# Timing of the gate stores and of the activation and gate reloads on the sync queue, in the dense expert phase

A Trainium2 kernel in raw Bass, reviewed for correctness before it was run.

## The reference

~~~python
import jax, jax.numpy as jnp
from jax import lax
import numpy as np
D_MODEL = 1024
BATCH = 1
SEQ = 512
DEPTH = 2
N_MIXERS = 2
NORM_EPS = 1e-6
MLA_HEADS = 8
MLA_Q_LORA = 384
MLA_KV_LORA = 256
MLA_NOPE = 128
MLA_ROPE = 64
MLA_V = 128
ROPE_THETA = 10000.0
ATTN_QBLOCK = 128
HG_HEADS = 8
HG_DK = D_MODEL // HG_HEADS
HG_DV = D_MODEL // HG_HEADS
HG_CHUNK = 64
PEER_HEADS = 8
PEER_NKEYS = 128
PEER_EXPERTS = PEER_NKEYS * PEER_NKEYS
PEER_QDIM = 256
PEER_HALF = PEER_QDIM // 2
PEER_TOPK = 16
PEER_TBLOCK = 128
kernel_name = 'hybrid_mla_hgrn2_peer'
def _rmsnorm(x, g):
    xf = x.astype(jnp.float32)
    y = xf * lax.rsqrt(jnp.mean(xf * xf, axis=-1, keepdims=True) + NORM_EPS)
    return (y * g.astype(jnp.float32)).astype(x.dtype)
def _rope_tables(positions):
    inv = ROPE_THETA ** (-jnp.arange(0, MLA_ROPE, 2, dtype=jnp.float32) / MLA_ROPE)
    ang = positions.astype(jnp.float32)[..., None] * inv
    return jnp.cos(ang), jnp.sin(ang)
def _rope(x, cos, sin):
    x1, x2 = jnp.split(x.astype(jnp.float32), 2, axis=-1)
    return jnp.concatenate([x1 * cos - x2 * sin, x2 * cos + x1 * sin], axis=-1).astype(x.dtype)
def _mla(h, cos, sin, w_in, q_norm, w_q_up, kv_norm, w_kv_up, w_out):
    B, S, _ = h.shape
    z = h @ w_in
    c_q = z[..., :MLA_Q_LORA]
    c_kv = z[..., MLA_Q_LORA:MLA_Q_LORA + MLA_KV_LORA]
    k_rope = _rope(z[..., MLA_Q_LORA + MLA_KV_LORA:], cos, sin)
    q = (_rmsnorm(c_q, q_norm) @ w_q_up).reshape(B, S, MLA_HEADS, MLA_NOPE + MLA_ROPE)
    q_nope = q[..., :MLA_NOPE]
    q_rope = _rope(q[..., MLA_NOPE:], cos[:, :, None], sin[:, :, None])
    kv = (_rmsnorm(c_kv, kv_norm) @ w_kv_up).reshape(B, S, MLA_HEADS, MLA_NOPE + MLA_V)
    k_nope = kv[..., :MLA_NOPE]
    v = kv[..., MLA_NOPE:]
    scale = (MLA_NOPE + MLA_ROPE) ** -0.5
    nb = S // ATTN_QBLOCK
    qn_b = (q_nope * scale).reshape(B, nb, ATTN_QBLOCK, MLA_HEADS, MLA_NOPE).swapaxes(0, 1)
    qr_b = (q_rope * scale).reshape(B, nb, ATTN_QBLOCK, MLA_HEADS, MLA_ROPE).swapaxes(0, 1)
    starts = jnp.arange(nb, dtype=jnp.int32) * ATTN_QBLOCK
    kpos = jnp.arange(S, dtype=jnp.int32)
    def block(args):
        qn, qr, start = args
        s = (jnp.einsum('bqhd,bkhd->bhqk', qn, k_nope)
             + jnp.einsum('bqhr,bkr->bhqk', qr, k_rope)).astype(jnp.float32)
        qpos = start + jnp.arange(ATTN_QBLOCK, dtype=jnp.int32)
        mask = kpos[None, :] <= qpos[:, None]
        s = jnp.where(mask, s, -jnp.inf)
        p = jax.nn.softmax(s, axis=-1).astype(v.dtype)
        return jnp.einsum('bhqk,bkhd->bqhd', p, v)
    o = lax.map(block, (qn_b, qr_b, starts))
    o = o.swapaxes(0, 1).reshape(B, S, MLA_HEADS * MLA_V)
    return o @ w_out
def _hgrn2(h, lb, w_in, out_norm, w_out):
    B, S, _ = h.shape
    F = HG_HEADS * HG_DK
    E = HG_HEADS * HG_DV
    z = h @ w_in
    q_pre = z[..., :F]
    f_pre = z[..., F:2 * F]
    i_in = z[..., 2 * F:2 * F + E]
    g_pre = z[..., 2 * F + E:]
    f = lb + (1.0 - lb) * jax.nn.sigmoid(f_pre.astype(jnp.float32))
    log_f = jnp.log(f)
    k = 1.0 - f
    q = jax.nn.silu(q_pre.astype(jnp.float32))
    v = i_in.astype(jnp.float32)
    nc = S // HG_CHUNK
    def chunks(t, d):
        return t.reshape(B, nc, HG_CHUNK, HG_HEADS, d).transpose(1, 0, 3, 2, 4)
    causal = jnp.tril(jnp.ones((HG_CHUNK, HG_CHUNK), dtype=bool))[:, :, None]
    def step(state, inp):
        qc, kc, vc, lfc = inp
        b = jnp.cumsum(lfc, axis=2)
        o_inter = jnp.einsum('bhtd,bhde->bhte', qc * jnp.exp(b), state)
        diff = b[:, :, :, None, :] - b[:, :, None, :, :]
        decay = jnp.where(causal, jnp.exp(jnp.where(causal, diff, 0.0)), 0.0)
        a = jnp.einsum('bhtd,bhsd,bhtsd->bhts', qc, kc, decay)
        o_intra = jnp.einsum('bhts,bhse->bhte', a, vc)
        b_last = b[:, :, -1:, :]
        state = (jnp.exp(b_last[:, :, 0, :])[..., None] * state
                 + jnp.einsum('bhsd,bhse->bhde', kc * jnp.exp(b_last - b), vc))
        return state, o_inter + o_intra
    state0 = jnp.zeros((B, HG_HEADS, HG_DK, HG_DV), jnp.float32)
    _, o = lax.scan(step, state0, (chunks(q, HG_DK), chunks(k, HG_DK), chunks(v, HG_DV), chunks(log_f, HG_DK)))
    o = o.transpose(1, 0, 3, 2, 4).reshape(B, S, HG_HEADS, HG_DV)
    o = o * lax.rsqrt(jnp.mean(o * o, axis=-1, keepdims=True) + NORM_EPS)
    o = o.reshape(B, S, E) * out_norm.astype(jnp.float32) * jax.nn.silu(g_pre.astype(jnp.float32))
    return o.astype(h.dtype) @ w_out
def _peer(h, w_q, sub_keys, u, v):
    B, S, D = h.shape
    xb = h.reshape(B * S // PEER_TBLOCK, PEER_TBLOCK, D)
    def block(xt):
        q = (xt @ w_q).reshape(PEER_TBLOCK, PEER_HEADS, 2, PEER_HALF)
        s = jnp.einsum('thpd,hpnd->thpn', q, sub_keys).astype(jnp.float32)
        s1, i1 = lax.top_k(s[:, :, 0], PEER_TOPK)
        s2, i2 = lax.top_k(s[:, :, 1], PEER_TOPK)
        cand = (s1[..., :, None] + s2[..., None, :]).reshape(PEER_TBLOCK, PEER_HEADS, PEER_TOPK * PEER_TOPK)
        cidx = (i1[..., :, None] * PEER_NKEYS + i2[..., None, :]).reshape(PEER_TBLOCK, PEER_HEADS, PEER_TOPK * PEER_TOPK)
        top, pos = lax.top_k(cand, PEER_TOPK)
        eidx = jnp.take_along_axis(cidx, pos, axis=-1)
        gates = jax.nn.softmax(top, axis=-1)
        act = jax.nn.gelu(jnp.einsum('td,thkd->thk', xt, u[eidx]).astype(jnp.float32), approximate=False)
        return jnp.einsum('thk,thkd->td', (gates * act).astype(xt.dtype), v[eidx])
    return lax.map(block, xb).reshape(B, S, D)
def setup_inputs(seed: int = 0) -> dict:
    key = jax.random.key(seed)
    ks = jax.random.split(key, 20)
    n_a = (DEPTH + N_MIXERS - 1) // N_MIXERS
    n_b = DEPTH // N_MIXERS
    F = HG_HEADS * HG_DK
    E = HG_HEADS * HG_DV
    def nrm(k, shape, scale):
        return jax.random.normal(k, shape, jnp.float32) * scale
    def gain(k, shape):
        return 1.0 + 0.02 * jax.random.normal(k, shape, jnp.float32)
    return {
        'x': nrm(ks[0], (BATCH, SEQ, D_MODEL), 1.0),
        'positions': jnp.broadcast_to(jnp.arange(SEQ, dtype=jnp.int32), (BATCH, SEQ)),
        'ln_mix': gain(ks[1], (DEPTH, D_MODEL)),
        'ln_ffn': gain(ks[2], (DEPTH, D_MODEL)),
        'ln_final': gain(ks[3], (D_MODEL,)),
        'mla_w_in': nrm(ks[4], (n_a, D_MODEL, MLA_Q_LORA + MLA_KV_LORA + MLA_ROPE), D_MODEL ** -0.5),
        'mla_q_norm': gain(ks[5], (n_a, MLA_Q_LORA)),
        'mla_w_q_up': nrm(ks[6], (n_a, MLA_Q_LORA, MLA_HEADS * (MLA_NOPE + MLA_ROPE)), MLA_Q_LORA ** -0.5),
        'mla_kv_norm': gain(ks[7], (n_a, MLA_KV_LORA)),
        'mla_w_kv_up': nrm(ks[8], (n_a, MLA_KV_LORA, MLA_HEADS * (MLA_NOPE + MLA_V)), MLA_KV_LORA ** -0.5),
        'mla_w_out': nrm(ks[9], (n_a, MLA_HEADS * MLA_V, D_MODEL), (MLA_HEADS * MLA_V) ** -0.5),
        'hg_w_in': nrm(ks[10], (n_b, D_MODEL, 2 * F + 2 * E), D_MODEL ** -0.5),
        'hg_lb': nrm(ks[11], (DEPTH, F), 0.5),
        'hg_out_norm': gain(ks[12], (n_b, E)),
        'hg_w_out': nrm(ks[13], (n_b, E, D_MODEL), E ** -0.5),
        'peer_w_q': nrm(ks[14], (DEPTH, D_MODEL, PEER_HEADS * PEER_QDIM), D_MODEL ** -0.5),
        'peer_sub_keys': nrm(ks[15], (DEPTH, PEER_HEADS, 2, PEER_NKEYS, PEER_HALF), PEER_HALF ** -0.5),
        'peer_u': nrm(ks[16], (DEPTH, PEER_EXPERTS, D_MODEL), D_MODEL ** -0.5),
        'peer_v': nrm(ks[17], (DEPTH, PEER_EXPERTS, D_MODEL), (PEER_HEADS * PEER_TOPK) ** -0.5),
    }
def reference(x, positions, ln_mix, ln_ffn, ln_final, mla_w_in, mla_q_norm, mla_w_q_up, mla_kv_norm,
              mla_w_kv_up, mla_w_out, hg_w_in, hg_lb, hg_out_norm, hg_w_out, peer_w_q, peer_sub_keys,
              peer_u, peer_v):
    cos, sin = _rope_tables(positions)
    p = jax.nn.softmax(hg_lb.astype(jnp.float32), axis=0)
    lb_all = jnp.cumsum(p, axis=0) - p[0:1]
    h = x
    for i in range(DEPTH):
        j = i // N_MIXERS
        hn = _rmsnorm(h, ln_mix[i])
        if i % N_MIXERS == 0:
            h = h + _mla(hn, cos, sin, mla_w_in[j], mla_q_norm[j], mla_w_q_up[j], mla_kv_norm[j],
                         mla_w_kv_up[j], mla_w_out[j])
        else:
            h = h + _hgrn2(hn, lb_all[i], hg_w_in[j], hg_out_norm[j], hg_w_out[j])
        h = h + _peer(_rmsnorm(h, ln_ffn[i]), peer_w_q[i], peer_sub_keys[i], peer_u[i], peer_v[i])
    return _rmsnorm(h, ln_final)
_drawn_inputs = setup_inputs
def setup_inputs(seed=0):
    import zlib
    import numpy as np
    out = dict(_drawn_inputs(seed))
    spreads = {}
    factors = {'ln_mix': 3.158,
     'ln_ffn': 41.147,
     'ln_final': 9.027,
     'mla_q_norm': 8.0,
     'mla_kv_norm': 8.0,
     'hg_out_norm': 18.052}
    for name, (base, spread) in spreads.items():
        noise = np.random.default_rng([zlib.crc32(name.encode()), seed]).standard_normal(out[name].shape)
        drawn = base * np.exp(spread * noise) if base else spread * noise
        out[name] = __import__('jax').numpy.asarray(drawn.astype(out[name].dtype))
    for name, factor in factors.items():
        out[name] = (out[name] * factor).astype(out[name].dtype)
    return out
~~~

## The kernel before

This version passed the check below.

Parts that the change does not touch are left out, as marked.

~~~python
from contextlib import ExitStack
import numpy as np
import concourse.bass as bass
from concourse import mybir
ALU = mybir.AluOpType
ACT = mybir.ActivationFunctionType
AX = mybir.AxisListType
F32 = mybir.dt.float32
F32R = mybir.dt.float32r
BF16 = mybir.dt.bfloat16
F16 = mybir.dt.float16
I32 = mybir.dt.int32
U32 = mybir.dt.uint32
P = 128
SEQ, DM = 512, 1024
TT = SEQ // P
KC = DM // P
HEADS = 8
EPS = 1e-6
Q_LORA, KV_LORA, NOPE, ROPE = 384, 256, 128, 64
QC, VC = Q_LORA // P, KV_LORA // P
ATT_SCALE = float(NOPE + ROPE) ** -0.5
THETA = 10000.0
NKEYS, TOPK = 128, 16
HK = HEADS * TOPK
AHEAD = 3
LEVELS = 7
STAIRS = 8 * TOPK + 8
LOWEST = -3.0e38
SMALLEST_F = 2.0 ** -63
INV_2PI = 1.0 / (2.0 * np.pi)
ROUNDER = 12582912.0
TWO_PI = [6.28125, 0.0019350051879882812]
TWO_PI.append(2.0 * np.pi - TWO_PI[0] - TWO_PI[1])
PI_BELOW = 3.1415925
RING = 4
APART = 2
AFTER_VALUES = (TT - 1, *range(TT - 1))
GF = 4
GG = NKEYS // GF
DENSE_T = TT - 1
D = DENSE_T * P
FAR = TT - 1
QUADS = D // 4
HALF_QUADS = 8
HALF_TOK = 4 * HALF_QUADS
HALVES = QUADS // HALF_QUADS
ROWS = 6
EARLY_ROWS = 4
FIRST_GATHER = 12
FIRST_DVE_LOW = 36
ROUTES_AT = 38
FIRST_QUAD, END_QUAD = 41, 118
FAR_STEPS = NKEYS - 6
STREAM = [("z", 7), ("q_up", 6), ("k_up", 2), ("v_up", 2), ("mla_out", 8),
          ("pq0", 16), ("u0", NKEYS), ("v0", NKEYS),
          ("hg_q", 8), ("hg_f", 8), ("hg_i", 8), ("hg_g", 8), ("hg_out", 8),
          ("pq1", 16), ("u1", NKEYS), ("v1", NKEYS)]
BASE, N_TILES = {}, 0
for _name, _n in STREAM:
    BASE[_name] = N_TILES
    N_TILES += _n
C_ID, C_ONE, C_IOTA, C_CAUSAL, C_INV, C_SGN, C_COLS = 0, 128, 256, 384, 512, 513, 514
G_NAMES = [("mix0", KC), ("ffn0", KC), ("mix1", KC), ("ffn1", KC), ("q", QC), ("kv", VC), ("out", KC),
           ("lb0", KC), ("lb1", KC)]
G_AT, G_COLS = {}, 0
for _name, _n in G_NAMES:
    G_AT[_name] = G_COLS
    G_COLS += _n
ARENA = 26304
M_LEVEL, M_IOTA, M_PAIR, M_COLS = SEQ, SEQ + 8 * P, SEQ + 9 * P, SEQ + 9 * P + 2 * TOPK
GATE_UNIT = 4096.0
def quads_before(tile):
    return QUADS * min(max(tile - FIRST_QUAD, 0), END_QUAD - FIRST_QUAD) // (END_QUAD - FIRST_QUAD)
def dots_before(tile):
    first = FIRST_DVE_LOW - RING + 1
    return HK * min(max(tile - first, 0), NKEYS - first) // (NKEYS - first)
def dots_done_by(count):
    return next(t for t in range(NKEYS) if dots_before(t + 1) >= count)
def low_by_dve(n):
    return any(BASE[f"u{k}"] + FIRST_DVE_LOW <= n < BASE[f"v{k}"] + NKEYS for k in range(2))
def adds_before(step):
    return min(HK * step // FAR_STEPS, HK)
def lows_before(n):
    return sum(not low_by_dve(k) for k in range(n)), sum(low_by_dve(k) for k in range(n))
class Banks:
    def __init__(self):
        self.bank, self.before, self.ready, self.frees = {}, {}, {}, {}
        self.signals = 0
        self.count = {"act": 0, "dve": 0, "exp": 0, "state": 0, "kd": 0, "sum": 0, "spread": 0, "gate": 0}
        self.turn, self.last = {}, {}
    def add(self, key, frees, tile=None, banks=tuple(range(8))):
        n = self.turn.get(banks, 0)
        self.turn[banks] = n + 1
        bank = self.bank[key] = banks[n % len(banks)]
        self.before[key] = self.last.get(bank)
        self.last[bank] = key
        if tile is None:
            self.signals += 1
            self.ready[key] = ("ps_ready", self.signals)
        else:
            self.ready[key] = ("tile_used", tile + 1)
        self.count[frees] += 1
        self.frees[key] = (frees, self.count[frees])
SPREAD_AT = {(5, 6): 0, (6, 3): 1, (6, 6): 2, (7, 3): 3}
ROOTS = [(0, 4), (4, 7), (7, 8)]
def gate_parts(h, p):
    n = 8 * h + p
    return (2, 1, 2, 1, 1, 1, 0, 0)[(n - 4) % 8] if 4 <= n < 8 * HEADS - 4 else 0
def gate_finished(n):
    return n // 8 if n % 8 == 5 else None
def recurrence():
    part = 0
    while part < KC:
        yield "gate", 0, part
        part += 1
    for n in range(8 * HEADS + 2):
        h, p = divmod(n, 8)
        if n < 8 * HEADS:
            if p == 1:
                yield "kd", h, 0
            yield "a", h, p
            if p == 3:
                yield "st", h, 0
            if (h, p) in SPREAD_AT:
                yield "spread", SPREAD_AT[h, p], 0
            for k in range(gate_parts(h, p)):
                yield "gate", part // KC, part % KC
                part += 1
        if n >= 2 and (n - 2) % 8 == 7:
            yield "values", (n - 2) // 8, 0
            yield "ho", (n - 2) // 8, 0
        if n % 8 == 0 and n >= 16:
            yield "hss", n // 8 - 2, 0
    yield "spread", 4, 0
    yield "project", 0, 0
    yield "hss", HEADS - 1, 0
    yield "spread", 5, 0
    yield "spread", 6, 0
    yield "project", 2, 0
    yield "spread", 7, 0
def plan():
    b = Banks()
    def norm(k):
        for c in range(KC):
            b.add(("xT", k, c), "dve")
    def eight(name, last_tile, frees, banks=tuple(range(8))):
        for n in range(8):
            b.add((name, n), frees, last_tile if n == 7 else None, banks)
    norm(0)
    for m in range(6):
        b.add(("z", m), "dve" if m >= 5 else "act", BASE["z"] + m)
    for n in range(2):
        b.add(("zss", n), "sum")
    b.add(("z", 6), "dve", BASE["z"] + 6)
    for m in range(16):
        end = 3 * m + 2
        b.add(("q_up", m), "act" if m < 8 else "dve", BASE["q_up"] + end // 8 if end % 8 == 7 else None)
    for m in range(8):
        end = 2 * m + 1
        b.add(("k_up", m), "act", BASE["k_up"] + end // 8 if end % 8 == 7 else None)
    eight("v_up", BASE["v_up"] + VC - 1, "act")
    for n in range(4 * HEADS + AHEAD + 1):
        if n < 4 * HEADS:
            b.add(("s", n), "exp", None, (0, 1, 2, 3))
        if AHEAD <= n < 4 * HEADS + AHEAD:
            b.add(("pT", n - AHEAD), "act", None, (4, 5))
        if n > AHEAD and (n - AHEAD) % 4 == 0:
            b.add(("o", (n - AHEAD) // 4 - 1), "dve", None, (6, 7))
    eight("mla_out", BASE["mla_out"] + 7, "dve")
    def peer(layer):
        norm(2 * layer + 1)
        for n in range(17):
            if n < 16:
                b.add((f"pq{layer}", n), "act", BASE[f"pq{layer}"] + n)
            if n >= 1:
                b.add((f"sc{layer}", n - 1), "act")
        for n in range(2 * DENSE_T):
            b.add((f"v{layer}", n), "dve", BASE[f"v{layer}"] + NKEYS - 1 if n == 2 * DENSE_T - 1 else None,
                  (4, 5, 6, 7, 0, 1))
    peer(0)
    norm(2)
    for n in range(8):
        b.add(("hg_q", n), "act", BASE["hg_q"] + n)
    for n in range(8):
        b.add(("hg_f", n), "act", BASE["hg_f"] + n)
    eight("hg_i", BASE["hg_i"] + 7, "act", (2, 3, 6, 0, 1, 4, 5, 7))
    for what, h, p in recurrence():
        if what == "a":
            b.add(("a", h, p), "dve", None, (0, 1))
        elif what == "gate":
            if p == 0:
                b.add(("hg_g", h), "gate", BASE["hg_g"] + h, (6,))
        elif what not in ("values", "project"):
            b.add((what, h), *{"spread": ("spread", None, (4,)), "kd": ("kd", None, (4,)), "st": ("state", None, (5,)),
                               "ho": ("act", None, (7,)), "hss": ("sum", None, (5,))}[what])
    eight("hg_out", BASE["hg_out"] + 7, "dve", (0, 1, 2, 3, 6, 7, 5, 4))
    peer(1)
    return b
def model(nc, x, pos, consts, masks, gains, fgain, frows, mla_t, hg_t, pq_t, keys_t, u_t, u_rows, v_t, out):
    jobs = plan()
    ctx = ExitStack()
    with ctx:
        def sb(name, shape, dt=F32):
            return ctx.enter_context(nc.sbuf_tensor(name, shape, dt))
        sems = {}
        def sem(name):
            if name not in sems:
                sems[name] = ctx.enter_context(nc.semaphore(name))
            return sems[name]
        acts_dram = nc.dram_tensor("acts_dram", [NKEYS, P, D], F32, kind="Internal").ap()
        gates_dram = nc.dram_tensor("gates_dram", [GG, P, HALVES, GF, HALF_TOK], F32, kind="Internal").ap()
        PS = ctx.enter_context(nc.psum_tensor("PS", [P, 8, 512], F32))
# ... lines 214 to 257 left out
        gate_st = cut(3072, 2, GG, GF, HALF_TOK)
        gate_ld = cut(3072, 2, HALVES, GF, HALF_TOK)
        cand = cut(3072, HEADS, STAIRS)
        hot = cut(4160, TOPK * HK // 2).bitcast(F16).rearrange("p (a n) -> p a n", a=TOPK)
# ... lines 262 to 292 left out
        e_all, diff, xx = cut(R0, 2, SEQ), cut(R0 + 1024, 2, SEQ), cut(R0 + 2048, 2, SEQ)
        kdec, kdT = cut(R0 + 3072, SEQ), cut(R0 + 3584, TT, P)
        a_sb = cut(R0 + 4096, 2, SEQ)
        state = cut(R0 + 5120, 3, P)
        lbt = cut(26272, 4, KC)
        mean_sq, root_sq, rstd = (cut(25984 + 32 * n, HEADS, TT) for n in range(3))
        spread_by = gb[:, 0:2, :].rearrange("p n (c t) -> p n c t", t=P)
        final_gain = cut(0, DM)
        final = cut(1024, TT, DM)
        ps_ready, tile_used = sem("ps_ready"), sem("tile_used")
        freed = {who: sem(f"{who}_freed") for who in ("act", "dve", "exp", "state", "kd", "sum", "spread", "gate")}
        hi_ready, pool_low, dve_low = sem("hi_ready"), sem("pool_low"), sem("dve_low")
        landed = [sem(f"landed{n}") for n in range(RING)]
        x_in = [sem(f"x_in{t}") for t in range(TT)]
        act_stored = [sem(f"act_stored{n}") for n in range(RING)]
        act_loaded = [sem(f"act_loaded{n}") for n in range(RING)]
        gate_stored = [sem(f"gate_stored{n}") for n in range(2)]
        gate_loaded = [sem(f"gate_loaded{n}") for n in range(2)]
        row_in = [sem(f"row_in{n}") for n in range(ROWS)]
        gelu_done = sem("gelu_done")
        gate_moved = sem("gate_moved")
        gates_made = sem("gates_made")
        onehots = sem("onehots")
        def tile_order(k):
            return AFTER_VALUES if k in (2, 4) else tuple(range(TT))
        def chunked(ap):
            return ap.rearrange("p (c t) -> p c t", t=P)
        def PSb(key):
            return PS[:, jobs.bank[key], :]
        def ready(eng, key):
            name, count = jobs.ready[key]
            eng.wait_ge(sem(name), count)
        def free(ins, key):
            return ins.then_inc(freed[jobs.frees[key][0]], 1)
        def was_freed(eng, key):
            frees, count = jobs.frees[key]
            eng.wait_ge(freed[frees], count)
        def wait_low(eng, n):
            by_pool, by_dve = lows_before(n)
            if low_by_dve(n):
                eng.wait_ge(dve_low, by_dve + 1)
            else:
                eng.wait_ge(pool_low, by_pool + 1)
        def row_landed(eng, layer, k):
            per_layer = len(range(k % ROWS, 2 * HK, ROWS))
            eng.wait_ge(row_in[k % ROWS], 16 * (per_layer * layer + k // ROWS + 1))
        def row_consumed(eng, layer, k):
            if k < HK:
                eng.wait_ge(sem("dotted"), HK * layer + k + 1)
            else:
                eng.wait_ge(sem("far_added"), HK * layer + k - HK + 1)
        def scaling(n):
            return PS[:, 2 + n % 2, :]
        def scaling_used(eng, n):
            if n >= 0 and n % 8 == 0:
                eng.wait_ge(sem("k_decayed"), n // 8 + 1)
            elif n >= 0:
                eng.wait_ge(sem("level_x"), n // 8 * LEVELS + n % 8)
        def product_at(ap, c):
            r, col = (c % RING % 2) * 4, D if c % RING < 2 else 0
            return ap[:, r:r + DENSE_T, col:col + P]
        u_at, v_at = u_rows, v_t.rearrange("l c p d -> (l c p) d")
        blocks = {
            "z": mla_t, "pq0": pq_t[0], "u0": u_t[0], "v0": v_t[0], "hg_q": hg_t, "pq1": pq_t[1],
            "u1": u_t[1], "v1": v_t[1],
        }
        block = ctx.enter_context(nc.Block())
        @block.sync
        def _(sp):
            def load_tile(n, src, slot):
                if n >= RING:
                    wait_low(sp, n - RING)
                sp.dma_start(w_raw[:, slot, :], src).then_inc(landed[slot], 16)
            def load_range(name, count, first=0):
                tiles = blocks[name]
                for k in range(first, first + count):
                    load_tile(BASE[name] + k, tiles[k], (BASE[name] + k) % RING)
            for t in range(TT):
                sp.dma_start(resid[:, t, :], x[t * P:(t + 1) * P, :]).then_inc(x_in[t], 16)
            sp.dma_start(gain[:, :], gains).then_inc(sem("gain_in"), 16)
            load_range("z", 2)
            sp.dma_start(const[:, P:C_COLS], consts[:, P:C_COLS]).then_inc(sem("const_in"), 16)
            sp.dma_start(posi, pos.partition_broadcast(P)).then_inc(sem("pos_in"), 16)
            load_range("z", 23, 2)
            sp.dma_start(mask_bits[:, :], masks).then_inc(sem("mask_in"), 16)
            def experts(layer):
                u, v = blocks[f"u{layer}"], blocks[f"v{layer}"]
                bu, bv = BASE[f"u{layer}"], BASE[f"v{layer}"]
                load_range(f"pq{layer}", RING)
                was_freed(sp, ("mla_out", 7) if layer == 0 else ("hg_out", 7))
                sp.dma_start(keysT, keys_t[layer]).then_inc(sem("keys_in"), 16)
                sp.dma_start(far_gain, frows[layer:layer + 1, :].partition_broadcast(P))\
                    .then_inc(sem("far_gain_in"), 16)
                load_range(f"pq{layer}", 16 - RING, RING)
                def store_act(c):
                    sp.wait_ge(gelu_done, NKEYS * layer + 4 + c + 1)
                    sp.dma_start(acts_dram[c], act_st[:, c % RING, :]).then_inc(act_stored[c % RING], 16)
                def store_gates(h):
                    sp.wait_ge(gate_moved, 4 + QUADS * layer + HALF_QUADS * (h + 1))
                    sp.dma_start(
                        gates_dram[:, :, h].rearrange("g p f t -> p g (f t)"),
                        gate_st[:, h % 2].rearrange("p g f t -> p g (f t)")).then_inc(gate_stored[h % 2], 16)
                def load_act(c):
                    sp.wait_ge(act_stored[c % RING], 16 * (NKEYS // RING * layer + c // RING + 1))
                    if c >= RING:
                        sp.wait_ge(sem("product_made"), NKEYS * layer + c - RING + 1)
                    sp.dma_start(act_ld[:, c % RING, :], acts_dram[c]).then_inc(act_loaded[c % RING], 16)
                def load_gates(g):
                    if g >= 2:
                        sp.wait_ge(sem("product_made"), NKEYS * layer + GF * (g - 1))
                    sp.dma_start(gate_ld[:, g % 2].rearrange("p h f t -> p (h f t)"),
                                 gates_dram[g].rearrange("p h f t -> p (h f t)")).then_inc(gate_loaded[g % 2], 16)
                stored = 0
                for s in range(2 * NKEYS + 8):
                    if s < NKEYS:
                        load_tile(bu + s, u[s], (bu + s) % RING)
                    elif s < 2 * NKEYS:
                        load_tile(bv + s - NKEYS, v[s - NKEYS], (bv + s - NKEYS) % RING)
                    if 8 <= s < NKEYS + 8:
                        store_act(s - 8)
                    if stored < HALVES and quads_before(s - 8) >= HALF_QUADS * (stored + 1):
                        store_gates(stored)
                        stored += 1
                    if s == NKEYS - 1:
                        for b in range(2):
                            sp.wait_ge(gate_stored[b], 16 * (HALVES // 2) * (layer + 1))
                        load_gates(0)
                    c = s - NKEYS - 1
                    if 0 <= c < NKEYS:
                        if c % GF == 2 and c // GF + 1 < GG:
                            load_gates(c // GF + 1)
                        load_act(c)
            experts(0)
            load_range("hg_q", 40)
            experts(1)
            sp.wait_ge(sem("final_free"), 1)
            sp.dma_start(final_gain, fgain.partition_broadcast(P)).then_inc(sem("fgain_in"), 16)
            for i, t in enumerate(tile_order(4)):
                sp.wait_ge(sem("final_made"), i + 1)
                sp.dma_start(out[t * P:(t + 1) * P, :], final[:, t, :]).then_inc(sem("out_done"), 16)
            sp.wait_ge(sem("out_done"), 16 * TT)
        @block.gpsimd
        def _(pool):
            def lows(first, end):
                for n in range(first, end):
                    pool.wait_ge(hi_ready, n + 1)
                    pool.tensor_tensor(w_lo[:, n % RING, :], w_raw[:, n % RING, :], f32(w_hi[:, n % RING, :]),
                                       ALU.subtract).then_inc(pool_low, 1)
            def gather(layer, first, end):
                for k in range(first, end):
                    if k >= ROWS:
                        row_consumed(pool, layer, k - ROWS)
                    elif layer:
                        row_consumed(pool, layer - 1, 2 * HK - 1)
                    at = row_at[:, k % HK:k % HK + 1]
                    pool.indirect_dma_start(row[k % ROWS], None, u_at if k < HK else v_at,
                                            bass.IndirectOffsetOnAxis(ap=at, axis=0))\
                        .then_inc(row_in[k % ROWS], 16)
            def gathers(layer):
                bu = BASE[f"u{layer}"]
                pool.wait_ge(sem("row_at"), layer + 1)
                pool.wait_ge(sem("far_scaled"), layer + 1)
                gather(layer, 0, EARLY_ROWS)
                lows(bu + FIRST_GATHER, bu + FIRST_DVE_LOW)
                pool.wait_ge(sem("routed"), layer + 1)
                gather(layer, EARLY_ROWS, 2 * HK)
            def take_diff(n):
                h, k = divmod(n, 8)
                if n >= 2:
                    pool.wait_ge(sem("level_exp"), n - 1)
                d = diff[:, n % 2, :]
                if k == 0:
                    b4 = chunked(gb[:, h, :])
                    ins = pool.tensor_tensor(chunked(d), b4[:, :, P - 1:P].broadcast_to([P, TT, P]), b4,
                                             ALU.subtract)
                else:
                    m = P >> k
                    bb = gb[:, h, :].rearrange("p (b m) -> p b m", m=2 * m)
                    ins = pool.tensor_tensor(d.rearrange("p (b m) -> p b m", m=2 * m), bb,
                                             bb[:, :, m - 1:m].broadcast_to([P, SEQ // (2 * m), 2 * m]),
                                             ALU.subtract)
                ins.then_inc(sem("level_diff"), 1)
            lows(0, BASE["u0"] + FIRST_GATHER)
            gathers(0)
            lows(BASE["hg_q"], BASE["hg_g"] + 2)
            pool.wait_ge(sem("cumulated"), HEADS)
            for n in range(8 * HEADS):
                take_diff(n)
                if n in (6, 9, 11):
                    lows(BASE["hg_g"] + n // 3, BASE["hg_g"] + n // 3 + 1) if n < 11 else                         lows(BASE["hg_g"] + RING, BASE["hg_g"] + RING + 1)
                elif n >= 16 and n % 8 == 0:
                    lows(BASE["hg_g"] + RING + n // 8 - 1, BASE["hg_g"] + RING + n // 8)
            lows(BASE["hg_out"] + RING - 1, BASE["u1"] + FIRST_GATHER)
            gathers(1)
        @block.scalar
        def _(act):
            step = [0]
            def chain(ins):
                step[0] += 1
                ins.then_inc(sem("act_step"), 1)
                act.wait_ge(sem("act_step"), step[0])
            def high(n, slot, lap):
                act.wait_ge(landed[slot], lap * 16 + 16)
                if n >= RING:
                    act.wait_ge(tile_used, n - (RING - 1))
                act.activation(w_hi[:, slot, :], w_raw[:, slot, :], ACT.Copy).then_inc(hi_ready, 1)
            def next_high(n):
                if n + RING < N_TILES:
                    high(n + RING, n % RING, (n + RING) // RING)
            def square_of_resid(k, i):
                t = tile_order(k)[i]
                if k >= 1:
                    act.wait_ge(sem("resid_done"), TT * (k - 1) + i + 1)
                else:
                    act.wait_ge(x_in[t], 16)
                act.activation(scaled[:, t, :], resid[:, t, :], ACT.Square, accum_out=stat[:, t:t + 1])\
                   .then_inc(sem("squares"), 1)
            def root_of_mean(k, i):
                t = tile_order(k)[i]
                act.wait_ge(sem("mean"), TT * k + i + 1)
                act.activation(stat[:, 8 + t:9 + t], stat[:, 4 + t:5 + t], ACT.Sqrt).then_inc(sem("root"), 1)
            def rstd_of_resid(k):
                for i in range(TT + 1) if k == 0 else range(k in (2, 4), TT):
                    if i < TT:
                        square_of_resid(k, i)
                    if k == 0 and i >= 1:
                        root_of_mean(k, i - 1)
                    if k >= 1:
                        root_of_mean(k, i)
            def norm(k, last_tile=None):
                rstd_of_resid(k)
                if k == 0:
                    for n in range(2):
                        high(n, n, 0)
                    act.wait_ge(sem("gain_in"), 16)
                else:
                    for n in range(last_tile - APART + 1, last_tile + 1):
                        next_high(n)
                for c in range(KC):
                    g = G_AT[["mix0", "ffn0", "mix1", "ffn1"][k]] + c
                    ready(act, ("xT", k, c))
                    act.activation(x_hi[:, c, :], PSb(("xT", k, c)), ACT.Copy,
                                   scale=gain[:, g:g + 1]).then_inc(sem("x_high"), 1)
            act.dma_start(ident, consts[:, 0:P]).then_inc(sem("ident_in"), 16)
            act.wait_ge(sem("one_made"), 1)
            act.activation(stat[:, 12:13], stat[:, 12:13], ACT.Sqrt)
            norm(0)
            for n in range(2, RING):
                high(n, n, 0)
# ... lines 542 to 593 left out
            for n in range(4 * HEADS):
                h, qt = n // 4, n % 4
                ready(act, ("pT", n))
                if qt == 0 and h >= 2:
                    ready(act, ("o", h - 2))
                free(act.activation(pT[:, h % 2, 0:qt + 1, qt * P:(qt + 1) * P],
                                    PSb(("pT", n))[:, 0:(qt + 1) * P].rearrange("p (j q) -> p j q", q=P),
                                    ACT.Copy), ("pT", n))
                if n + AHEAD < 4 * HEADS:
                    exponent(n + AHEAD)
                if n >= 5 and (n - 5) % 4 == 0:
                    head_high((n - 5) // 4)
            head_high(HEADS - 1)
            for n in range(8 - APART):
                next_high(BASE["mla_out"] + n)
            def experts(layer):
# ... lines 610 to 635 left out
                def move_gates(q):
                    h, k = q // HALF_QUADS, q % HALF_QUADS
                    act.wait_ge(gates_made, 4 + QUADS * layer + q + 1)
                    if k == 0 and h + HALVES * layer >= 2:
                        act.wait_ge(gate_stored[h % 2], 16 * (HALVES // 2 * layer + h // 2))
                    act.activation(
                        gate_st[:, h % 2].rearrange("p g f t -> p (g f) t")[:, :, 4 * k:4 * k + 4],
# ... lines 643 to 657 left out
                for s in range(2 * NKEYS):
# ... lines 659 to 661 left out
                    if s < NKEYS:
                        for q in range(quads_before(s), quads_before(s + 1)):
                            move_gates(q)
                        gelu(s)
# ... lines 666 to 751 left out
            for h in range(HEADS):
                if h >= 1:
                    decay(h)
                for k in range(8):
                    if 8 * h + k >= 2:
                        level_exp(8 * h + k)
                    if k == 5:
                        ready(act, ("kd", h))
                        free(act.activation(kdT.rearrange("p a b -> p (a b)"), PSb(("kd", h)), ACT.Copy),
                             ("kd", h))
                    if k == 6 and h >= 1:
                        head_out(h - 1)
                    if (h, k) in ((0, 2), (0, 3)):
# ... lines 765 to 790 left out
        def _(dve):
            step = [0]
            def chain(ins):
                step[0] += 1
                ins.then_inc(sem("dve_step"), 1)
                dve.wait_ge(sem("dve_step"), step[0])
            def wide(ap, shape, at):
                return ap.unsqueeze(at).broadcast_to(shape)
# ... lines 799 to 812 left out
            def norm(k, name=None, scale=scale_rows):
                for i in range(TT + 1):
                    if i == 1 and k in (2, 4):
                        scale(k, 0)
                    if i < TT and (i or k not in (2, 4)):
                        if name is not None:
                            add_to_resid(name, tile_order(k)[i])
                        if i >= 2 or i == 1 and k not in (2, 4):
                            scale(k, i - 1)
                        mean_square(k, i)
# ... lines 823 to 847 left out
            for n in range(2):
# ... lines 849 to 855 left out
                if n == 1:
                    chain(dve.tensor_scalar(r, r, 0.5 * np.pi, None, ALU.add))
                dve.tensor_scalar(r, r, PI_BELOW, -PI_BELOW, ALU.min, ALU.max).then_inc(sem("angle"), 1)
            dve.wait_ge(sem("sines"), 2)
            chain(dve.tensor_scalar(sinT, sinT, const[:, C_SGN:C_SGN + 1], None, ALU.mult))
# ... lines 861 to 901 left out
            def row_max(n):
# ... lines 903 to 907 left out
                chain(dve.tensor_tensor(s[:, qt * P:(qt + 1) * P], s[:, qt * P:(qt + 1) * P], causal, ALU.add))
                chain(dve.tensor_reduce(row_top[n % AHEAD], s[:, 0:(qt + 1) * P], AX.X, ALU.max))
                dve.tensor_scalar(row_bias[n % AHEAD], row_top[n % AHEAD], -ATT_SCALE, None, ALU.mult)\
                   .then_inc(sem("bias"), 1)
            dve.wait_ge(sem("gain_in"), 16)
            dve.tensor_tensor(lbt[:, 2, :], gain[:, G_AT["lb0"]:G_AT["lb0"] + KC],
                              gain[:, G_AT["lb1"]:G_AT["lb1"] + KC], ALU.max).then_inc(sem("bound"), 1)
            dve.wait_ge(sem("bound"), 1)
            both = gain[:, G_AT["lb0"]:G_AT["lb0"] + 2 * KC].rearrange("p (s k) -> p s k", s=2)
# ... lines 917 to 920 left out
            for n in range(4 * HEADS):
# ... lines 922 to 927 left out
                if n + AHEAD < 4 * HEADS:
                    row_max(n + AHEAD)
                if n >= 6 and (n - 6) % 4 == 0:
                    h = (n - 6) // 4
                    dve.wait_ge(sem("o_high"), h + 1)
# ... lines 933 to 944 left out
            def sixteen(values, places, source, groups):
                for half in range(2):
                    part = slice(8 * half, 8 * half + 8)
                    for g in range(groups):
                        ins = dve.max(values(g)[:, part], source(g))
                    chain(ins)
                    for g in range(groups):
# ... lines 952 to 956 left out
            def route(layer, t):
# ... lines 958 to 970 left out
                chain(dve.tensor_copy(halff, halfu))
                dve.scalar_tensor_tensor(place[:, 0], halff[:, 2], float(TOPK - STAIRS), halff[:, 0], ALU.add, ALU.max)
                chain(dve.scalar_tensor_tensor(place[:, 1], halff[:, 2], float(8 * TOPK), halff[:, 1],
                                               ALU.is_lt, ALU.mult))
# ... lines 975 to 989 left out
            def experts(layer):
# ... lines 991 to 1079 left out
                for s in range(FIRST_DVE_LOW - RING + 1, 2 * NKEYS):
                    if s == ROUTES_AT - 4:
                        gates()
                    if s == ROUTES_AT + 1:
                        routes()
                    while octet < QUADS // 2 and 2 * octet < quads_before(s + 2):
                        make_onehots(octet)
                        octet += 1
# ... lines 1088 to 1110 left out
            for h in range(HEADS):
# ... lines 1112 to 1114 left out
                chain(dve.tensor_scalar(gk[:, h, :], gb[:, h, :], -1.0, 1.0, ALU.mult, ALU.add))
                dve.tensor_scalar(gb[:, h, :], gb[:, h, :], SMALLEST_F, None, ALU.max)\
                   .then_inc(sem("forget"), 1)
            dve.wait_ge(sem("mask_in"), 16)
# ... lines 1119 to 1194 left out
            for n in range(8 * HEADS):
                h, k = divmod(n, 8)
                scale_level(n)
                if n >= 2:
                    mask_level(n - 2)
                if k == 3 and h >= 2:
                    head_mean(h - 2)
                if gate_finished(n) is not None:
# ... lines 1203 to 1246 left out
        def _(pe):
# ... lines 1248 to 1277 left out
            def token_major(name, kcs, x_at, x_wait, apart=1, first=0):
# ... lines 1279 to 1284 left out
                for t in range(TT):
                    for kc in range(kcs - apart, kcs):
# ... lines 1287 to 1289 left out
                        for n in (2 * t, 2 * t + 1):
                            mm = half_row(name, kcs, x_at, kc, n)
                            if kc == kcs - 1:
                                end(mm, (name, n))
                        if t == TT - 1 and kc < kcs - 1:
                            mm.then_inc(tile_used, 1)
            def norm(k):
# ... lines 1297 to 1327 left out
            def blocks_of(name, count, kcs, x_at):
                for m in range(count):
                    begin((name, m))
                    for kc in range(kcs):
                        b = kcs * m + kc
                        n = BASE[name] + b // 8
                        w = slice(b % 8 * P, b % 8 * P + P)
                        if name == "q_up" and m == 0:
                            pe.wait_ge(sem("latent_low"), kc + 1)
                        if b % 8 == 0:
                            wait_low(pe, n)
                        mm = three(PSb((name, m)), w_hi[:, n % RING, w], w_lo[:, n % RING, w],
                                   x_hi[:, x_at + kc, :], x_lo[:, x_at + kc, :], kc == 0, kc == kcs - 1)
                        if b % 8 == 7 and kc < kcs - 1:
                            mm.then_inc(tile_used, 1)
                    end(mm, (name, m))
# ... lines 1344 to 1349 left out
            for n in range(4 * HEADS + AHEAD + 1):
# ... lines 1351 to 1357 left out
                if AHEAD <= n < 4 * HEADS + AHEAD:
# ... lines 1359 to 1365 left out
                    end(mm, ("pT", k))
                if n > AHEAD and (n - AHEAD) % 4 == 0:
                    h = (n - AHEAD) // 4 - 1
                    begin(("o", h))
# ... lines 1370 to 1377 left out
            def experts(layer):
# ... lines 1379 to 1416 left out
                for c in range(NKEYS):
                    if c == ROUTES_AT:
                        route_rows()
                    for q in range(quads_before(c), quads_before(c + 1)):
                        spread(q)
                    wait_low(pe, bu + c)
# ... lines 1423 to 1431 left out
                for c in range(NKEYS - APART):
                    wait_low(pe, bv + c)
                    pe.wait_ge(sem("product_low"), NKEYS * layer + c + 1)
                    for n in range(2 * DENSE_T):
                        if c == 0 and n == 4:
                            pe.wait_ge(gelu_done, NKEYS * (layer + 1) + 2)
                        mm = value_rows(c, n)
                    mm.then_inc(tile_used, 1)
                for t in range(DENSE_T):
                    for c in range(NKEYS - APART, NKEYS):
# ... lines 1442 to 1444 left out
                        for n in (2 * t, 2 * t + 1):
                            mm = value_rows(c, n)
                        if t == DENSE_T - 1 and c < NKEYS - 1:
                            mm.then_inc(tile_used, 1)
                pe.wait_ge(gelu_done, NKEYS * (layer + 1) + 4)
# ... lines 1450 to 1457 left out
            for what, h, p in recurrence():
# ... lines 1459 to 1503 left out
                elif what == "gate":
# ... lines 1505 to 1509 left out
                    mm = three(PSb(("hg_g", h)), w_hi[:, n % RING, w], w_lo[:, n % RING, w], x_hi[:, p, :],
                               x_lo[:, p, :], p == 0, p == KC - 1)
                    if h == HEADS - 1 and p < 3:
                        mm.then_inc(sem("gate_room"), 1)
                    if p == KC - 1:
# ... lines 1515 to 1573 left out
def kernel(**inputs):
# ... lines 1575 to 1609 left out
    args = [nc.dram_tensor(k, v.shape, _mybir.dt.from_np(v.dtype), kind="ExternalInput").ap()
            for k, v in arrays.items()]
    args.append(nc.dram_tensor("out_0", (SEQ, DM), _mybir.dt.float32, kind="ExternalOutput").ap())
# ... lines 1613 to 1616 left out
~~~

## The change

The change tightens the hand-over from the u half of the dense expert phase to the v half. Each gate half is stored three steps sooner, so the wait for the gate stores at the end of the u half costs less. The first three activation tiles are reloaded a few steps before the v tiles begin, and later ones one step sooner, so that the first products find their operands already in SBUF. The schedule is held in a helper, `act_loads_before`, in the style of `quads_before` and `adds_before`.

~~~diff
--- before.py
+++ after.py
@@ -46,8 +46,9 @@
 HALF_TOK = 4 * HALF_QUADS
 HALVES = QUADS // HALF_QUADS
 ROWS = 6
 EARLY_ROWS = 4
+ACTS_EARLY = 3
 FIRST_GATHER = 12
 FIRST_DVE_LOW = 36
 ROUTES_AT = 38
 FIRST_QUAD, END_QUAD = 41, 118
@@ -80,8 +81,10 @@
 def low_by_dve(n):
     return any(BASE[f"u{k}"] + FIRST_DVE_LOW <= n < BASE[f"v{k}"] + NKEYS for k in range(2))
 def adds_before(step):
     return min(HK * step // FAR_STEPS, HK)
+def act_loads_before(step):
+    return min(max(min(2 * (step - NKEYS + 3), ACTS_EARLY), step - NKEYS, 0), NKEYS)
 def lows_before(n):
     return sum(not low_by_dve(k) for k in range(n)), sum(low_by_dve(k) for k in range(n))
 class Banks:
     def __init__(self):
@@ -409,17 +412,16 @@
                     elif s < 2 * NKEYS:
                         load_tile(bv + s - NKEYS, v[s - NKEYS], (bv + s - NKEYS) % RING)
                     if 8 <= s < NKEYS + 8:
                         store_act(s - 8)
-                    if stored < HALVES and quads_before(s - 8) >= HALF_QUADS * (stored + 1):
+                    if stored < HALVES and quads_before(s - 5) >= HALF_QUADS * (stored + 1):
                         store_gates(stored)
                         stored += 1
                     if s == NKEYS - 1:
                         for b in range(2):
                             sp.wait_ge(gate_stored[b], 16 * (HALVES // 2) * (layer + 1))
                         load_gates(0)
-                    c = s - NKEYS - 1
-                    if 0 <= c < NKEYS:
+                    for c in range(act_loads_before(s), act_loads_before(s + 1)):
                         if c % GF == 2 and c // GF + 1 < GG:
                             load_gates(c // GF + 1)
                         load_act(c)
             experts(0)
~~~

## The check

The check is the build for the chip, then a run in the instruction-level simulator with its race detector on. The run must end, and the outputs must be finite and agree with the reference within bounds. The ways it can end:

A. it passes
B. a data race: two accesses to the same memory (SBUF, PSUM or DRAM) that nothing orders, a PSUM bank conflict among them
C. a semaphore race: a wait that different increments can meet, or an increment or clear that is not ordered with a wait and can change what the wait sees
D. deadlock or hang: instructions wait on each other for ever, whether the build finds the cycle, the simulator stops, or the run times out
E. NaN or inf turns up in an output or on the way
F. wrong values: finite, but they differ from the reference by more than the check allows
G. a read of memory that was never written or still holds another tile's data, or an access out of bounds
H. the build refuses the kernel: no space, an operand or instruction that the hardware rules do not allow, or a check of the builder such as low-precision accumulation
I. the chip stops the program with an error

## The review, before the run

**New load schedule.** `act_loads_before` gives 0 at step 125, 2 at 126, 3 at 127 through 131, 4 at 132 and 128 at 256. The loop therefore issues c = 0, 1 at s = 125, c = 2 at s = 126, and c = s − 128 from s = 131 on. Every c comes exactly once and in order, so the counts on `act_loaded` are unchanged.

**Gate stores.** `quads_before(s - 5)` reaches 8(k+1) at tile 41 + ceil(6.417(k+1)). Half 10 is stored at s = 117 and half 11 at s = 123. All 12 halves are issued before s = 127, and the 6-step spacing suits the single `if`. At step s, `store_gates` waits for moves that the scalar engine makes at step s − 6 or before. Those need tiles that were loaded earlier, so no cycle shows.

**`acts_dram`.** `load_act` still waits on `act_stored` for its own c, and tile 0 was stored at s = 8. Safe.

**`gates_dram` and `gate_ld` (least trust).** The load loop also carries `if c % GF == 2 and c // GF + 1 < GG: load_gates(c // GF + 1)`. For c = 2 this issues `load_gates(1)`, now at s = 126. `load_gates` waits on nothing for g < 2. The only wait of the sync queue for the gate stores is `sp.wait_ge(gate_stored[b], 16 * (HALVES // 2) * (layer + 1))`, under `if s == NKEYS - 1`, which is s = 127. Before the change c = 2 came at s = 131, after that wait. Now it comes one trip ahead of it.

Other waits could order the stores indirectly.
- `move_gates` waits for `gate_stored[h % 2]` at `16 * (HALVES // 2 * layer + h // 2)`. For h = 10 this proves halves 0 to 8 of the even slot, and for h = 11 halves 1 to 9 of the odd slot.
- The sync queue inherits that through `gate_moved`, so halves 0 to 9 are known to be stored.
- Halves 10 and 11 are covered by no visible wait before s = 127. At s = 126 the queue waits only on the lows, `gelu_done` and `act_stored`, and those visibly follow other work.

Two overlaps follow.
- DRAM: each store writes `gates_dram[:, :, h]` for every g. The load reads `gates_dram[1]` over all 12 halves, including 10 and 11.
- SBUF: `gate_st` and `gate_ld` both start at `cut(3072, ...)`. `gate_st[0]` spans columns 3072 to 7168, and `gate_ld[1]` spans 4608 to 6144. The load writes columns that the half 10 store reads.

The Trainium skill's DMA page says that two DMAs on one queue are not ordered and that only the completion semaphore orders them. Three steps of slack after s = 123 probably let the bytes land in simulated time, but that is timing, not order.

**`act_ld`.** Its address is in lines left out. If it lies within 3072 to 11264, the loads at s = 125 need to be checked against `gate_st` too. For c < `RING` they have no reuse wait of their own.

**Later loads one step sooner.** At s = c + 128 the queue waits for products through c − 4, and for gate loads through c − 3, with tile v + c already issued. If the vector engine's lows before product c reach only tile v + c, this closes. The margin is thin.

**Semaphores.** `gate_loaded[1]` now rises before `gate_loaded[0]`, but they are separate semaphores with unchanged counts. The waits on `act_stored` and `product_made` keep their old targets.

**Shapes, numerics, build.** No operand, shape or dtype changes. If the bytes land in time, the values are the same.

A 0.07, B 0.84, C 0.02, D 0.04, E 0.005, F 0.01, G 0.01, H 0.003, I 0.002.

Forecast: B

## The result

The version failed with a data race.

~~~text
RaceCondition: Single-core race (core 0)
READ(gates_dram) without proper synchronization with prior op WRITE(gates_dram) that updates gate_stored1 to 96, but this READ only waited on gate_stored1 >= 80. Both are SDMA packets (numbered per (queue, engine) ring, over the whole run, in the order their producers registered them): prior is packets on HWDGE queue of SP (qSPDynamicHW) engines 0,1,2,3,4,5,6,7,8,9,10,11,12,13,14,15 (#302 on engine 0); current is packets on HWDGE queue of SP (qSPDynamicHW) engines 0,1,2,3,4,5,6,7,8,9,10,11,12,13,14,15 (#311 on engine 0): same ring (engine 0), but no packet from #302 up to (not including) #311  [cut]
Prior Instruction I-644 :  SP DMACopy wait:S[gate_moved]>=100 out=[dt.float32@gates_dram_set+1408:[[1536, 128], [196608, 32], [1, 128]]] in=[dt.float32@arena_set+7168:[[26304, 128], [128, 32], [1, 128]]] queue=qSPDynamicHW mode=Copy oob_is_err=True cce_op=AluOpType.bypass single_packet=False ant_dge_precooked=True  update:S[gate_stored1]+=16
Current Instruction I-661 :  SP DMACopy out=[dt.float32@arena_set+4608:[[26304, 128], [1, 1536]]] in=[dt.float32@gates_dram_set+196608:[[1536, 128], [1, 1536]]] queue=qSPDynamicHW mode=Copy oob_is_err=True cce_op=AluOpType.bypass single_packet=False ant_dge_precooked=True  update:S[gate_loaded1]+=16
~~~

## The repair

A later version passed the same check. Against the failing version:

~~~diff
--- before.py
+++ after.py
@@ -414,20 +414,21 @@
                     if 8 <= s < NKEYS + 8:
                         store_act(s - 8)
                     if stored < HALVES and quads_before(s - 5) >= HALF_QUADS * (stored + 1):
                         store_gates(stored)
                         stored += 1
                     if s == NKEYS - 1:
                         for b in range(2):
                             sp.wait_ge(gate_stored[b], 16 * (HALVES // 2) * (layer + 1))
                         load_gates(0)
+                        load_gates(1)
                     for c in range(act_loads_before(s), act_loads_before(s + 1)):
-                        if c % GF == 2 and c // GF + 1 < GG:
+                        if c % GF == 2 and 1 <= c // GF < GG - 1:
                             load_gates(c // GF + 1)
                         load_act(c)
             experts(0)
             load_range("hg_q", 40)
             experts(1)
             sp.wait_ge(sem("final_free"), 1)
             sp.dma_start(final_gain, fgain.partition_broadcast(P)).then_inc(sem("fgain_in"), 16)
             for i, t in enumerate(tile_order(4)):
                 sp.wait_ge(sem("final_made"), i + 1)
~~~

## Why

The fault is that `load_gates(1)` is issued one trip before the wait it depends on.

**The new position.** `act_loads_before` gives 0 at step 125, 2 at 126, 3 at 127 to 131 and 4 at 132. The loop therefore handles c = 0 and 1 at s = 125, c = 2 at s = 126 and c = 3 at s = 131. The loop body still carried `if c % GF == 2 and c // GF + 1 < GG:`, so c = 2 issues `load_gates(1)` at s = 126.

`load_gates` has no wait for g < 2. The wait of the sync queue for all gate stores, `sp.wait_ge(gate_stored[b], 16 * (HALVES // 2) * (layer + 1))`, stands under `if s == NKEYS - 1:`, which is s = 127. In the version before, c = 2 came at s = 131, after that wait.

**The tool message.**
- The prior write waits for `gate_moved` >= 100. That is 4 + 8 · 12, so it is `store_gates(11)` of layer 0.
- Its output offset 1408 is 11 · 128, and its source 7168 is `gate_st[1]`.
- The current read starts at 196608 = 128 · 1536, which is `gates_dram[1]`. It writes arena column 4608, which is `gate_ld[1]`, and prints no wait.
- The write of half 11 is the sixth store on `gate_stored1`, so it raises it to 96.
- The value 80 fits `move_gates`: for h = 11 the scalar engine waits for 16 · 5 = 80, and the sync queue inherits this through `gate_moved`. That proves half 9 and not half 11.

The packet numbers fit as well, if each DMA counts once on engine 0. After the store at s = 123 (#302) come two DMAs at s = 124, four at s = 125, two more at s = 126, and then the load as #311.

**The repair.** `load_gates(1)` directly after `load_gates(0)` puts the read behind the wait on both `gate_stored` semaphores. For layer 0 these must reach 96, so all twelve stores have completed. The new condition `1 <= c // GF < GG - 1` stops c = 2 from issuing it again. It leaves groups 2 to 31 where they were, so each group is still loaded once. The two lines belong together, and they add a real order rather than silence the check.

`ACTS_EARLY`, the early `load_act` calls and `quads_before(s - 5)` are all kept in the version that passed. The check finds no fault in them once the gate load is moved out. Going back to `s - 8` alone would not help: half 11 would then be stored at s = 126, just before the load (not run).

**Not settled.** The message is cut, and it names half 11 only. Whether half 10 was also unordered, in DRAM or through the overlap of `gate_st[0]` with `gate_ld[1]`, is not shown. Whether stale bytes were read in simulated time is not shown either.

## On a chip

Possibly: the Trainium skill's page "DMA: Bandwidth & Descriptors" says that a DMA reading bytes an earlier DMA writes can see stale data even on the same engine and queue, so group 1 could be loaded with old bytes for half 11, giving wrong gates. The same page reports a measurement in which stale reads vanished once five or more packets lay between, and calls it an observation and not a guarantee, so harm may be rare. No chip run is shown.

## The review in hindsight

The review named the fault and the letter. The deciding step was to tabulate `act_loads_before`, see c = 2 at s = 126, and find the sync queue's only wait for the gate stores at s = 127. It then showed that the indirect route through `move_gates` stops at half 9 in the odd slot, which is the 80 against 96 of the message.

One step claims more than was checked: "Halves 10 and 11 are covered by no visible wait before s = 127." The tile load at s = 126 runs `wait_low(sp, n - RING)` for tile 122 of u, which was loaded at s = 122 on the same queue, after half 10 at s = 117. The low part follows the high part, and `high` waits for `landed`. A DMA's semaphore write lands only after earlier writes of that SDMA engine, so half 10 was probably ordered, and with it the claimed overlap of `gate_st[0]` and `gate_ld[1]`. The vector engine's side of that chain is not printed, so this stays an inference. It does not reach half 11, stored at s = 123.

The doubt about `act_ld` is answered by the repaired run, which keeps those loads at s = 125 and passes.

## What to carry to other kernels

When a loop's schedule is pulled forward, list everything that rides on its index, not only the operation the change is about. For each rider, find the wait that protected it and compare trip numbers; a wait that stood earlier only by position in the code protects nothing once the operation moves past it. On the sync queue, as here, a reload that reads the bytes a store wrote needs the store's completion proven by a semaphore, and a count inherited through another engine may stop one store short.
